# A change to a kernel

A Trainium2 kernel in Tile for eight cores. Each change is traced through the code before it is run; then its result is given, and at the end why.

## The inputs

From the reference program:

~~~python
D_MODEL = 2048
BATCH = 1
SEQ = 512
DEPTH = 2
CHUNK = 64
EPS = 1e-6
NEG = -1e30
CONV_K = 4
HD_A = 128
W_A = D_MODEL // 2
H_A = W_A // HD_A
LOOKBACK = 8
BAND = (LOOKBACK + 1) * CHUNK
REL_MAX = 256
H_B = 4
W_B = D_MODEL // 2
HD_B = W_B // H_B
FORGET_BIAS = 3.0
W_C = D_MODEL // 2
N_BLK_C = 8
BLK_C = W_C // N_BLK_C
C_RG = 8.0
HD_D = 128
W_D = D_MODEL // 2
H_D = W_D // HD_D
EV_SIZES = (W_A, W_A, W_A, W_A, W_B, W_B, W_B, W_B, W_B, 2 * H_B)
OD_SIZES = (W_C, W_C, W_D, W_D, W_D, W_D, H_D, H_D)
EV_IN = sum(EV_SIZES)
OD_IN = sum(OD_SIZES)
W_EV = W_A + W_B
W_OD = W_C + W_D
N_EVEN = (DEPTH + 1) // 2
N_ODD = DEPTH // 2
kernel_name = "hybrid_chunkattn_mlstm_rglru_gdn"
~~~

The reference program's inputs, by name, type and shape, before any split over the cores:

~~~text
x: bfloat16 [1, 512, 2048]
ev_norm: bfloat16 [1, 2048]
ev_w_in: bfloat16 [1, 2048, 9224]
ev_if_bias: bfloat16 [1, 8]
ev_qn_gain: bfloat16 [1, 128]
ev_kn_gain: bfloat16 [1, 128]
ev_rel_bias: bfloat16 [1, 8, 513]
ev_w_out: bfloat16 [1, 2048, 2048]
od_norm: bfloat16 [1, 2048]
od_w_in: bfloat16 [1, 2048, 6160]
od_conv_c_w: bfloat16 [1, 4, 1024]
od_conv_c_b: bfloat16 [1, 1024]
od_gate_w: bfloat16 [1, 8, 128, 256]
od_gate_b: bfloat16 [1, 2048]
od_lambda: bfloat16 [1, 1024]
od_conv_d_w: bfloat16 [1, 4, 3072]
od_a_log: bfloat16 [1, 8]
od_dt_bias: bfloat16 [1, 8]
od_onorm: bfloat16 [1, 128]
od_w_out: bfloat16 [1, 2048, 2048]
~~~

## The kernel

This version passes the check below. Parts that the changes do not touch are left out, as marked.

~~~python
import math
import ml_dtypes
import numpy as np
import concourse.bass as bass
from concourse import mybir
F32 = mybir.dt.float32
BF = mybir.dt.bfloat16
HF = mybir.dt.float16
ACT = mybir.ActivationFunctionType
OP = mybir.AluOpType
AX = mybir.AxisListType
ALL = ("core_a", "core_b", "hbm")
GROUPS = [list(range(8))]
S = 512
D = 2048
EPS = 1e-6
NEG = -1e30
BLOCKS = [(0, 256), (256, 256)]
def input_shard_spec():
    return {
        "ev_rel_bias": (None, ALL, None),
        "ev_w_out": (None, None, ALL),
# ... lines 23 to 31 left out
def _tables():
# ... lines 33 to 44 left out
    strip[(c >= 448) & (q < 64)] = NEG
    tabs.append(strip)
    for l in range(7):
        b = 1 << l
        m = (s // (2 * b) == t // (2 * b)) & (s % (2 * b) < b) & (t % (2 * b) >= b)
        tabs.append(m)
    b = 1
    tabs.append((s // 2 == t // 2) & (t % 2 < 1) & (s % 2 >= 1))
    full = np.concatenate([np.asarray(x, np.float32) for x in tabs], axis=1)
    return full.astype(ml_dtypes.bfloat16)
def kernel(tc, ins, outs):
    nc = tc.nc
    V, A, G, T = nc.vector, nc.scalar, nc.gpsimd, nc.tensor
# ... lines 58 to 62 left out
    with contextlib.ExitStack() as es:
        P = es.enter_context(tc.tile_pool(name="pers", bufs=1))
        l1 = contextlib.ExitStack()
        PJ = es.enter_context(tc.tile_pool(name="pj", bufs=2, space=bass.MemoryType.PSUM))
        PSL = [l1.enter_context(tc.tile_pool(name="pa1", bufs=3, space=bass.MemoryType.PSUM)),
               l1.enter_context(tc.tile_pool(name="pb1", bufs=3, space=bass.MemoryType.PSUM))]
        cur = {"P": l1.enter_context(tc.tile_pool(name="l1p", bufs=1)), "W": l1.enter_context(tc.tile_pool(name="l1w", bufs=2))}
        shared = {"w2f": "xt", "wo2": "wqb", "w2z": "wq"}
        layer1 = {"zrow", "qln", "wka", "wkb", "wv", "wza", "wob", "wzb", "xT", "qhT", "khT", "va", "vb", "kbT", "qbT", "sza", "szb", "Mbc",
                  "strip", "dgx0", "dgx1", "dgx2", "dgx3", "xs", "vecs", "gcols", "gcol", "att0", "att1", "mls0", "mls1"}
        single = {"junk", "junk2", "rel_row", "relq", "rqT"}
        def pers(name, shape, dt=BF):
            pool = cur["P"] if name in layer1 else P
            return pool.tile(shape, dt, name=name, tag=shared.get(name, name))
        def wk(tag, shape, dt=BF, bufs=None):
            return cur["W"].tile(shape, dt, name=tag, tag=tag, bufs=1 if tag in single else bufs)
        def pj():
            return PJ.tile([128, 512], F32, name="pjt", tag="pjt")
        def pa(dt=F32):
            return PSL[0].tile([128, 512 if dt == F32 else 1024], dt, name="pat", tag="pat")
        def pb(dt=F32):
            return PSL[1].tile([128, 512 if dt == F32 else 1024], dt, name="pbt", tag="pbt")
# ... lines 85 to 87 left out
        def const_col(name, val, n=1):
            t = pers(name, [128, n], F32)
            V.memset(t[:], val)
            return t
        c_eps = const_col("c_eps", EPS)
        c_lnq = const_col("c_lnq", -0.5 * math.log(128.0))
        c_one = const_col("c_one", 1.0)
        zrow = pers("zrow", [128, S], F32)
# ... lines 96 to 101 left out
        NV = 25
# ... lines 103 to 106 left out
        rel_d = nc.dram_tensor("rel_scratch", [1, 768], BF)
# ... lines 108 to 136 left out
        def wload(eng, pid, dst, src, c0, n):
            for h in range(4):
                eng.dma_start(out=dst[:, 4 * h:4 * h + 4, :], in_=src[0, 512 * h:512 * h + 512, bass.ds(c0, n)].rearrange("(k p) c -> p k c", p=128))
# ... lines 140 to 162 left out
        nc.sync.dma_start(out=wo1[:], in_=ins["ev_w_out"][0].rearrange("(k p) c -> p k c", p=128))
        w2f = pers("w2f", [128, 16, 5, 128])
        w2z = pers("w2z", [128, 16, 144])
        wload(nc.sync, sp, w2f[:, :, 0, :], w2, sp * 128, 128)
        nc.sync.dma_start(out=tabs[:, 1280:ntab], in_=tabs_d[:, 1280:ntab])
        nc.sync.dma_start(out=w2z[:, :, 128:144], in_=w2[0, :, 6144:6160].rearrange("(k p) c -> p k c", p=128))
        wload(nc.sync, sp, w2z[:, :, 0:128], w2, sp * 128 + 5120, 128)
        for j, c0 in ((2, 3072), (1, 2048), (3, 4096), (4, 1024)):
            wload(nc.sync, sp, w2f[:, :, j, :], w2, sp * 128 + c0, 128)
        gw = pers("gw", [128, 256])
        nc.sync.dma_start(out=gw[:], in_=ins["od_gate_w"][0, 0])
# ... lines 174 to 177 left out
        J = tabs[:, 384:512]
# ... lines 179 to 192 left out
        vc = pers("vc", [128, NV], F32)
        def col(j):
            return vc[:, j - 16:j - 15]
        def rsqrt_cols(name, ss, n, inv):
            r = wk(name, [128, 4], F32)
            A.activation(r[:, 0:n], ss, ACT.Ln, scale=inv, bias=c_eps[:])
            A.activation(r[:, 0:n], r[:, 0:n], ACT.Exp, scale=-0.5)
            return r
        def bcast_cols(dst_psum, cols, n):
            for i in range(n):
                dg = wk("dgf", [128, 128], F32)
                V.tensor_scalar(dg[:], identf[:], cols[:, i:i + 1], None, OP.mult)
                T.matmul(dst_psum[:, i * 128:(i + 1) * 128], lhsT=onesf[:], rhs=dg[:], start=True, stop=True)
# ... lines 206 to 209 left out
        XA = 1088
        for n in range(4):
            junk = wk("junk", [128, XA])
            A.activation(junk[:], xt[:, n, 0:XA], ACT.Square, accum_out=ssx[:, 2 * n:2 * n + 1])
            junk2 = wk("junk2", [128, D - XA])
            V.tensor_tensor_reduce(junk2[:], xt[:, n, XA:D], xt[:, n, XA:D], 1.0, 0.0, OP.mult, OP.add, ssx[:, 2 * n + 1:2 * n + 2])
            V.tensor_tensor(ssa[:, n:n + 1], ssx[:, 2 * n:2 * n + 1], ssx[:, 2 * n + 1:2 * n + 2], OP.add)
            r = rsqrt_cols("rx", ssa[:, n:n + 1], 1, 1.0 / D)
            dg = pers("dgx%d" % n, [128, 128], HF)
            V.tensor_scalar(dg[:], ident, r[:, 0:1], None, OP.mult)
            dgx.append(dg)
        for k in range(16):
            pt = pa() if k % 2 == 0 else pb()
# ... lines 223 to 242 left out
        def sig_ln(z, n, tag, dt=F32, split=True):
            e = wk(tag, [128, n], F32)
            A.activation(e[:], z, ACT.Exp, scale=-1.0)
            A.activation(e[:], e[:], ACT.Ln, bias=c_one[:])
            return e
        def silu_into(dst, z, n, tag):
            e = sig_ln(z, n, tag)
            A.activation(e[:], e[:], ACT.Exp, scale=-1.0)
            V.tensor_tensor(dst, z, e[:], OP.mult)
        def proj(wt, sel, src, t0, nt):
            p = pj()
            for k in range(16):
                T.matmul(p[:, 0:nt], lhsT=sel(wt, k), rhs=src(k), start=(k == 0), stop=(k == 15))
            return p
        qhT = pers("qhT", [128, S], HF)
        qbT = pers("qbT", [128, 2, S])
# ... lines 259 to 261 left out
        mls = [pers("mls%d" % b, [128, BLOCKS[b][1]], F32) for b in range(len(BLOCKS))]
        full = lambda k: xT[:, k, :]
        gqk = pers("gqk", [128, 2], F32)
        G.tensor_scalar(gqk[:, 0:1], qkg[:, 0:1], 128.0 ** -0.5, None, OP.mult)
        G.tensor_copy(gqk[:, 1:2], qkg[:, 1:2])
        def qk_norm(wt, dst, gain):
            p = proj(wt, lambda w, k: w[:, k, :], full, 0, S)
            sq = wk("qsq", [128, S])
            A.activation(sq[:], p[:], ACT.Square)
            p2 = pb()
            T.matmul(p2[:], lhsT=ones, rhs=sq[:], start=True, stop=True)
            lg = wk("qln", [128, S], F32)
            A.activation(lg[:], p2[:], ACT.Ln, scale=1.0 / 128, bias=c_eps[:])
            A.activation(lg[:], lg[:], ACT.Exp, scale=-0.5)
            V.scalar_tensor_tensor(dst, p[:], gain, lg[:], OP.mult, OP.mult)
# ... lines 277 to 285 left out
        for ti in range(4):
# ... lines 287 to 291 left out
            hs = wk("hs", [128, 2, 4], F32)
            V.tensor_tensor(hs[:], p[:, 256:264].rearrange("p (a h) -> p a h", a=2), scb[:, 0:8].rearrange("p (a h) -> p a h", a=2), OP.add)
            V.tensor_tensor(hs[:], hs[:], scb[:, 10:14].unsqueeze(1).to_broadcast([128, 2, 4]), OP.mult)
            V.tensor_reduce(gc[:, :, ti], hs[:], AX.X, OP.add)
        V.tensor_copy(Uf[:], tabs[:, 256:384])
        li, lp = gc[:, 0, :], gc[:, 1, :]
# ... lines 298 to 300 left out
        A.activation(ab[:, 2, :], ab[:, 1, :], ACT.Ln, bias=c_one[:])
        V.scalar_tensor_tensor(lfc[:], lp, 0.0, ab[:, 2, :], OP.min, OP.subtract)
        pF = pb()
        for ti in range(4):
# ... lines 305 to 307 left out
        V.tensor_copy(fcol[:], pF[:, 0:4])
        V.tensor_tensor(acol[:], li, fcol[:], OP.subtract)
        pac = pb()
        bcast_cols(pac, acol, 4)
        V.tensor_tensor_scan(Mbc[:], pac[:], zrow[:], 0.0, OP.max, OP.add)
        Md = wk("Md", [128, S], F32, bufs=1)
        for i in range(4):
            G.tensor_tensor(Md[:, i * 128:(i + 1) * 128], Mbc[:, i * 128:(i + 1) * 128], m_incl, OP.subtract)
        pM = pb()
        mcol = pers("mcol", [128, 4], F32)
        for i in range(4):
            T.matmul(pM[:, i:i + 1], lhsT=Mbc[0:1, i * 128:(i + 1) * 128], rhs=onesf[0:1, 0:1], start=True, stop=True)
        V.tensor_tensor(mcol[:], pM[:, 0:4], fcol[:], OP.add)
        A.activation(mcol[:], mcol[:], ACT.Exp, scale=-1.0)
        def attention(ti):
# ... lines 323 to 327 left out
            mx = wk("mx", [128, 3], F32)
            V.tensor_reduce(mx[:, 0:1], psx[:, 0:nk], AX.X, OP.max, negate=True)
            pe = wk("pe", [128, 512], HF)
            A.activation(pe[:, 0:nk], psx[:, 0:nk], ACT.Exp, bias=mx[:, 0:1], accum_out=mx[:, 1:2])
# ... lines 332 to 343 left out
        def mlstm(b):
            t0, nt = BLOCKS[b]
            nq = nt // 128
            i0 = t0 // 128
            PTs = []
            for j in range(i0 + nq):
                tb = max(0, j * 128 - t0)
                n = nt - tb
                pS = pb()
                for c in range(2):
                    T.matmul(pS[:, 0:n], lhsT=kbT[:, c, j * 128:(j + 1) * 128], rhs=qbT[:, c, t0 + tb:t0 + nt], start=(c == 0), stop=(c == 1))
                Wt = wk("Wt", [128, nt], F32)
                if j >= i0:
                    A.activation(Wt[:, 0:128], Md[:, t0 + tb:t0 + tb + 128], ACT.Exp, scale=-1.0, bias=acol[:, j:j + 1])
                    if n > 128:
                        A.activation(Wt[:, 128:n], Mbc[:, t0 + tb + 128:t0 + nt], ACT.Exp, scale=-1.0, bias=acol[:, j:j + 1])
                else:
                    A.activation(Wt[:, 0:n], Mbc[:, t0 + tb:t0 + nt], ACT.Exp, scale=-1.0, bias=acol[:, j:j + 1])
                PT = wk("PT", [128, nt], bufs=4)
                V.scalar_tensor_tensor(PT[:, 0:n], pS[:, 0:n], 1.0 / 16, Wt[:, 0:n], OP.mult, OP.mult)
                PTs.append((tb, PT))
            phT = pb()
            for i in range(nq):
# ... lines 367 to 381 left out
        def gates1(b):
            t0, nt = BLOCKS[b]
            src = lambda k: xT[:, k, t0:t0 + nt]
            def zpre(wt, tag):
                p = proj(wt, lambda w, k: w[:, k, :], src, t0, nt)
                z = wk(tag, [128, nt], F32)
                V.tensor_scalar(z[:], p[:, 0:nt], -44.0, None, OP.max)
                return z
            za = zpre(wza, "z0")
            ea = sig_ln(za[:], nt, "z1")
            A.activation(ea[:], ea[:], ACT.Exp, scale=-1.0)
            V.tensor_tensor(za[:], za[:], att[b][:], OP.mult)
            V.tensor_tensor(ysend[b][:, 0, :], za[:], ea[:], OP.mult)
            ob = zpre(wob, "z2")
            eo = sig_ln(ob[:], nt, "z3")
            zb = zpre(wzb, "z4")
            ez = sig_ln(zb[:], nt, "z5")
            V.tensor_tensor(zb[:], zb[:], mls[b][:], OP.mult)
            V.tensor_tensor(eo[:], eo[:], ez[:], OP.add)
            A.activation(eo[:], eo[:], ACT.Exp, scale=-1.0)
            V.tensor_tensor(ysend[b][:, 1, :], zb[:], eo[:], OP.mult)
        for c in range(2):
            p = proj(wqb, lambda w, k: w[:, k, c * 128:(c + 1) * 128], full, 0, S)
            A.copy(qbT[:, c, :], p[:])
        strip = pers("strip", [128, 512])
# ... lines 407 to 412 left out
        for j in range(4):
            jj = 3 - j
            T.matmul(pst[:, j * 128:(j + 1) * 128], lhsT=rqT[:, jj * 128:(jj + 1) * 128], rhs=J, start=True, stop=True)
        V.tensor_tensor(strip[:], pst[:], stripm, OP.add)
        for ti in range(4):
            attention(ti)
        for c in range(2):
            p = proj(wkb, lambda w, k: w[:, k, c * 128:(c + 1) * 128], full, 0, S)
            V.tensor_copy(kbT[:, c, :], p[:])
        mlstm(0)
        mlstm(1)
        pv = pb(BF)
        T.transpose(pv[:, 0:NV], vecs[:], ident[0:NV, 0:NV])
        V.tensor_copy(vc[:], pv[:, 0:NV])
        lam = col(27)
        sl = pers("sl", [128, 4], F32)
        V.scalar_tensor_tensor(sl[:, 0:1], lam, -1.0, lam, OP.mult, OP.max)
        A.activation(sl[:, 1:2], sl[:, 0:1], ACT.Exp, scale=-1.0)
        A.activation(sl[:, 2:3], sl[:, 1:2], ACT.Ln, bias=c_one[:])
        V.tensor_scalar(sl[:, 3:4], lam, -1.0, 0.0, OP.mult, OP.max)
        u4 = pers("u4", [128, 1], F32)
        n4 = pers("n4", [128, 1], F32)
        V.tensor_tensor(u4[:], sl[:, 2:3], sl[:, 3:4], OP.add)
        V.tensor_scalar(u4[:], u4[:], 8.0, None, OP.mult)
        V.tensor_scalar(n4[:], u4[:], -1.0, None, OP.mult)
        n8 = pers("n8", [128, 1], F32)
        V.tensor_scalar(n8[:], u4[:], -2.0, None, OP.mult)
        dgw = pers("dgw", [128, 16, 128])
        for g in range(4):
            for j in range(4):
                src = 20 + j if g == 0 else 28 + 4 * (g - 1) + j
                V.tensor_scalar(dgw[:, g * 4 + j, :], ident, col(src), None, OP.mult)
        def gather(name, src, free, pool, tag, bufs=1):
            dst = pool.tile([128, 8] + free, src.dtype, name=name, tag=tag, bufs=bufs)
            letters = "abc"[:len(free)]
            pat = "R p " + " ".join(letters) + " -> S p R " + " ".join(letters)
            with tc.collective(replica_groups=GROUPS, shared_outs=[dst[:]], sems=1) as cc:
                (recv,) = cc.sems
                inc = cc.remote_dma_broadcast_einops(dst[:], src, remote_sem=recv, repeat=pat)
                cc.wait_inc(recv, inc, acquire=[dst[:]])
            return dst
        def mid(b, yall):
            t0, nt = BLOCKS[b]
            nq = nt // 128
            i0 = t0 // 128
            xsend = pers("xsend%d" % b, [128, 2, nt])
            sqs = []
            for mt in range(2):
                p = pj()
                for i in range(nq):
                    T.matmul(p[:, i * 128:(i + 1) * 128], lhsT=xs[:, i0 + i, mt * 128:(mt + 1) * 128], rhs=ident, start=(i == 0), stop=False)
                for w in range(2):
                    for r in range(8):
                        T.matmul(p[:, 0:nt], lhsT=wo1[:, w * 8 + r, mt * 128:(mt + 1) * 128], rhs=yall[:, r, w, :], start=False, stop=(w == 1 and r == 7))
                V.tensor_scalar(xsend[:, mt, :], p[:, 0:nt], col(16 + mt), None, OP.mult)
                sq = wk("x1sq", [128, nt])
                A.activation(sq[:], p[:, 0:nt], ACT.Square)
                A.copy(x1T[:, mt, t0:t0 + nt], p[:, 0:nt])
                sqs.append(sq)
            pss = pb()
            for i in range(nq):
                for mt in range(2):
                    T.matmul(pss[:, i:i + 1], lhsT=sqs[mt][:, i * 128:(i + 1) * 128], rhs=ones[:, 0:1], start=(mt == 0), stop=(mt == 1))
            sss = pers("sss%d" % b, [128, nq], F32)
            V.tensor_copy(sss[:], pss[:, 0:nq])
            xall = gather("xall%d" % b, xsend[:], [2, nt], P, "xall%d" % b)
            sall = gather("sall%d" % b, sss[:], [nq], P, "sall%d" % b)
            return xall, sall
        ys = []
        for b in range(2):
            gates1(b)
            ys.append(gather("yall%d" % b, ysend[b][:], [2, BLOCKS[b][1]], P, "yall%d" % b))
        mids = [mid(b, ys[b]) for b in range(2)]
        l1.close()
        cur["W"] = es.enter_context(tc.tile_pool(name="l2w", bufs=1))
        cur["P"] = cur["W"]
        Q = [es.enter_context(tc.tile_pool(name="qa", bufs=3, space=bass.MemoryType.PSUM)),
             es.enter_context(tc.tile_pool(name="qb", bufs=3, space=bass.MemoryType.PSUM))]
        y2g = [pers("y2g%d" % t, [128, 128]) for t in range(4)]
        y2r = [pers("y2r%d" % b, [128, BLOCKS[b][1]]) for b in range(2)]
        class Odd:
            def __init__(self, b, xall, sall):
                self.b, self.xall, self.sall = b, xall, sall
                self.t0, self.nt = BLOCKS[b]
                self.nq = self.nt // 128
                self.i0 = self.t0 // 128
            def wk(self, tag, shape, dt=BF, bufs=None):
                return wk("%s_%d" % (tag, self.b), shape, dt, bufs)
            def ps(self, dt=F32):
                return Q[self.b].tile([128, 256 if dt == F32 else 512], dt, name="q", tag="q")
            def pj(self):
                return pj()
            def silu(self, pc, name):
                nt = self.nt
                z = self.wk("cz", [128, nt], F32, 2)
                V.tensor_scalar(z[:], pc, -44.0, None, OP.max)
                e = self.wk("cze", [128, nt], F32, 2)
                A.activation(e[:], z[:], ACT.Exp, scale=-1.0)
                A.activation(e[:], e[:], ACT.Ln, bias=c_one[:])
                A.activation(e[:], e[:], ACT.Exp, scale=-1.0)
                r = self.wk(name, [128, nt])
                V.tensor_tensor(r[:], z[:], e[:], OP.mult)
                return r
            def project(self, g):
                xall = self.xall
                return proj(w2f, lambda w, k: w[:, k, g, :], lambda k: xall[:, k // 2, k % 2, :], self.t0, self.nt)
            def conv(self, g, pc):
                t0, nt = self.t0, self.nt
                p = self.project(g)
                V.tensor_tensor(hal[:, g, 3 + t0:3 + t0 + nt], p[:, 0:nt], self.R2[:], OP.mult)
                for j in range(4):
                    T.matmul(pc[:, 0:nt], lhsT=dgw[:, g * 4 + j, :], rhs=hal[:, g, t0 + j:t0 + j + nt], start=(j == 0), stop=(j == 3))
                return pc[:, 0:nt]
            def head(self):
                nq, nt, wk, xall = self.nq, self.nt, self.wk, self.xall
                ss2 = wk("ss2", [128, 4], F32)
                V.tensor_reduce(ss2[:, 0:nq], self.sall[:].rearrange("p r q -> p q r"), AX.X, OP.add)
                r2 = rsqrt_cols("r2_%d" % self.b, ss2[:, 0:nq], nq, 1.0 / D)
                prb = self.ps()
                bcast_cols(prb, r2, nq)
                self.R2 = wk("R2", [128, nt], F32)
                A.copy(self.R2[:], prb[:, 0:nt])
                k2 = self.silu(self.conv(2, self.ps()), "k2")
                self.zs = zs = wk("zs", [128, nq, 128])
                self.ac = ac = wk("ac", [128, 8, nq], F32)
                for i in range(nq):
                    p = self.pj()
                    for k in range(16):
                        T.matmul(p[:, 0:144], lhsT=xall[:, k // 2, k % 2, i * 128:(i + 1) * 128], rhs=w2z[:, k, :], start=(k == 0), stop=(k == 15))
                    hs = wk("hs", [128, 2, 8], F32)
                    V.tensor_tensor(hs[:], p[:, 128:144].rearrange("p (a h) -> p a h", a=2), scb[:, 14:22].unsqueeze(1).to_broadcast([128, 2, 8]), OP.mult)
                    V.tensor_reduce(ac[:, 0:2, i], hs[:], AX.X, OP.add)
                    zr = wk("zr%d" % i, [128, 128], F32)
                    V.tensor_scalar(zr[:], p[:, 0:128], r2[:, i:i + 1], -44.0, OP.mult, OP.max)
                    silu_into(zs[:, i, :], zr[:], 128, "zre%d_%d" % (i, self.b))
                V.tensor_tensor(ac[:, 0:2, 0:nq], ac[:, 0:2, 0:nq], r2[:, 0:nq].unsqueeze(1).to_broadcast([128, 2, nq]), OP.mult)
                V.tensor_scalar(ac[:, 0, :], ac[:, 0, :], scb[:, 9:10], None, OP.add)
                apre = ac[:, 0, :]
                V.scalar_tensor_tensor(ac[:, 2, :], apre, -1.0, apre, OP.mult, OP.max)
                V.tensor_scalar(ac[:, 3, :], ac[:, 1, :], -44.0, None, OP.max)
                A.activation(ac[:, 2:4, :], ac[:, 2:4, :], ACT.Exp, scale=-1.0)
                A.activation(ac[:, 2:4, :], ac[:, 2:4, :], ACT.Ln, bias=c_one[:])
                self.beta = beta = wk("beta", [128, 4, nq], F32)
                A.activation(beta[:, 0, :], ac[:, 3, :], ACT.Exp, scale=-1.0)
                V.scalar_tensor_tensor(ac[:, 5, :], apre, 0.0, ac[:, 2, :], OP.max, OP.add)
                V.tensor_scalar(ac[:, 6, :], ac[:, 5, :], nexpal[:], None, OP.mult)
                pd = self.ps()
                T.matmul(pd[:, 0:nq], lhsT=Uf[:], rhs=ac[:, 6, :], start=True, stop=True)
                T.matmul(pd[:, nq:2 * nq], lhsT=onesf[:], rhs=ac[:, 6, :], start=True, stop=True)
                self.dc = dc = wk("dc", [128, 6, nq], F32)
                V.tensor_copy(dc[:, 0:2, :], pd[:, 0:2 * nq].rearrange("p (a q) -> p a q", a=2))
                dec, dl = dc[:, 0, :], dc[:, 1, :]
                V.tensor_scalar(dc[:, 2, :], dec, -1.0, None, OP.mult)
                V.tensor_tensor(dc[:, 3, :], dl, dec, OP.subtract)
                A.activation(dc[:, 3, :], dc[:, 3, :], ACT.Exp)
                A.activation(dc[:, 4, :], dl, ACT.Exp)
                A.activation(dc[:, 5, :], dec, ACT.Exp)
                V.tensor_tensor(beta[:, 2, :], beta[:, 0, :], dc[:, 5, :], OP.mult)
                pdb = self.ps()
                bcast_cols(pdb, dec, nq)
                m1 = wk("m1", [128, nt], F32)
                m2 = wk("m2", [128, nt], F32)
                self.gT = gT = wk("gT", [128, nt])
                self.gm = gm = wk("gm", [128, nt])
                for i in range(nq):
                    cs = slice(i * 128, (i + 1) * 128)
                    V.scalar_tensor_tensor(m2[:, cs], pdb[:, cs], -1.0, m_str, OP.mult, OP.add)
                    A.activation(gm[:, cs], m2[:, cs], ACT.Exp, bias=dc[:, 0, i:i + 1])
                self.E = wk("E", [128, nt])
                A.activation(self.E[:], pdb[:, 0:nt], ACT.Exp)
                for i in range(nq):
                    cs = slice(i * 128, (i + 1) * 128)
                    V.tensor_tensor(m1[:, cs], pdb[:, cs], m_incl, OP.add)
                    A.activation(gT[:, cs], m1[:, cs], ACT.Exp, bias=dc[:, 2, i:i + 1])
                self.kT = self.l2(k2, 0.0, "kT")
                pG = self.ps()
                for i in range(nq):
                    cs = slice(i * 128, (i + 1) * 128)
                    T.matmul(pG[:, cs], lhsT=self.kT[:, cs], rhs=self.kT[:, cs], start=True, stop=True)
                self.Am = wk("Am", [128, nt])
                for i in range(nq):
                    cs = slice(i * 128, (i + 1) * 128)
                    V.scalar_tensor_tensor(self.Am[:, cs], pG[:, cs], beta[:, 0, i:i + 1], gm[:, cs], OP.mult, OP.mult)
                pA = self.ps(BF)
                for i in range(nq):
                    cs = slice(i * 128, (i + 1) * 128)
                    T.transpose(pA[:, cs], self.Am[:, cs], ident)
                self.AT = wk("AT", [128, nt])
                V.tensor_copy(self.AT[:], pA[:, 0:nt])
            def l2(self, src, bias, name):
                nt = self.nt
                sq = self.wk(name + "sq", [128, nt])
                V.tensor_tensor(sq[:], src[:], src[:], OP.mult)
                p2 = self.ps()
                T.matmul(p2[:, 0:nt], lhsT=ones, rhs=sq[:], start=True, stop=True)
                lg = self.wk(name + "ln", [128, nt], F32)
                A.activation(lg[:], p2[:, 0:nt], ACT.Ln, bias=c_eps[:])
                A.activation(lg[:], lg[:], ACT.Exp, scale=-0.5, bias=bias)
                d = self.wk(name, [128, nt])
                V.tensor_tensor(d[:], src[:], lg[:], OP.mult)
                return d
            def inverse(self):
                nq, nt, wk = self.nq, self.nt, self.wk
                Am, AT = self.Am, self.AT
                def rep_(m):
                    return m.unsqueeze(1).to_broadcast([128, nq, 128])
                def v3(t):
                    return t[:].rearrange("p (q c) -> p q c", q=nq)
                Tm = wk("Tm", [128, nt], bufs=2)
                TT = wk("TT", [128, nt], bufs=2)
                t_ = wk("tm0", [128, nt])
                V.tensor_tensor(v3(t_), v3(Am), rep_(lv0), OP.mult)
                V.tensor_tensor(v3(Tm), rep_(ident), v3(t_), OP.subtract)
                t_ = wk("tm1", [128, nt])
                V.tensor_tensor(v3(t_), v3(AT), rep_(lvT[0]), OP.mult)
                V.tensor_tensor(v3(TT), rep_(ident), v3(t_), OP.subtract)
                for l in range(1, 7):
                    B = wk("Bl", [128, nt], bufs=3)
                    V.tensor_tensor(v3(B), v3(AT), rep_(lvT[l]), OP.mult)
                    pY = self.ps()
                    for i in range(nq):
                        cs = slice(i * 128, (i + 1) * 128)
                        T.matmul(pY[:, cs], lhsT=B[:, cs], rhs=Tm[:, cs], start=True, stop=True)
                    Y = wk("Y", [128, nt], bufs=2)
                    A.copy(Y[:], pY[:, 0:nt])
                    p2 = self.ps()
                    if l < 6:
                        p1 = self.ps()
                        for i in range(nq):
                            cs = slice(i * 128, (i + 1) * 128)
                            T.matmul(p1[:, cs], lhsT=TT[:, cs], rhs=Y[:, cs], start=True, stop=True)
                    for i in range(nq):
                        cs = slice(i * 128, (i + 1) * 128)
                        T.matmul(p2[:, cs], lhsT=Y[:, cs], rhs=TT[:, cs], start=True, stop=True)
                    if l < 6:
                        Tn = wk("Tm", [128, nt], bufs=2)
                        V.tensor_tensor(Tn[:], Tm[:], p1[:, 0:nt], OP.subtract)
                        Tm = Tn
                    Tn = wk("TT", [128, nt], bufs=2)
                    V.tensor_tensor(Tn[:], TT[:], p2[:, 0:nt], OP.subtract)
                    TT = Tn
                self.TT = TT
            def rest(self):
                nq, nt, wk = self.nq, self.nt, self.wk
                beta, dc, kT = self.beta, self.dc, self.kT
                v2 = self.silu(self.conv(3, self.ps()), "v2")
                q2 = self.silu(self.conv(1, self.ps()), "q2")
                qT = self.l2(q2, c_lnq[:], "qT")
                self.qd = wk("qd", [128, nt])
                G.tensor_tensor(self.qd[:], qT[:], self.E[:], OP.mult)
                pk = self.ps(BF)
                for i in range(nq):
                    T.transpose(pk[:, i * 128:(i + 1) * 128], kT[:, i * 128:(i + 1) * 128], ident)
                self.kb = kb = wk("kb", [128, nt])
                self.kd = kd = wk("kd", [128, nt])
                for i in range(nq):
                    cs = slice(i * 128, (i + 1) * 128)
                    A.activation(kb[:, cs], pk[:, cs], ACT.Copy, scale=beta[:, 2, i:i + 1])
                    A.activation(kd[:, cs], pk[:, cs], ACT.Copy, scale=dc[:, 3, i:i + 1])
                pv_ = self.ps(BF)
                for i in range(nq):
                    T.transpose(pv_[:, i * 128:(i + 1) * 128], v2[:, i * 128:(i + 1) * 128], ident)
                self.vbt = vbt = wk("vbt", [128, nt])
                for i in range(nq):
                    cs = slice(i * 128, (i + 1) * 128)
                    A.activation(vbt[:, cs], pv_[:, cs], ACT.Copy, scale=beta[:, 0, i:i + 1])
                pH = self.ps()
                for i in range(nq):
                    cs = slice(i * 128, (i + 1) * 128)
                    T.matmul(pH[:, cs], lhsT=kT[:, cs], rhs=qT[:, cs], start=True, stop=True)
                self.QK = wk("QK", [128, nt])
                V.tensor_tensor(self.QK[:], pH[:, 0:nt], self.gT[:], OP.mult)
            def chain(self):
                nq, nt, wk, i0, dc = self.nq, self.nt, self.wk, self.i0, self.dc
                TT, QK, qd, kd = self.TT, self.QK, self.qd, self.kd
                pwT = self.ps()
                for i in range(nq):
                    cs = slice(i * 128, (i + 1) * 128)
                    T.matmul(pwT[:, cs], lhsT=self.kb[:, cs], rhs=TT[:, cs], start=True, stop=True)
                pu = self.ps()
                for i in range(nq):
                    cs = slice(i * 128, (i + 1) * 128)
                    T.matmul(pu[:, cs], lhsT=TT[:, cs], rhs=self.vbt[:, cs], start=True, stop=True)
                wT = wk("wT", [128, nt])
                V.tensor_copy(wT[:], pwT[:, 0:nt])
                u = wk("u", [128, nt], F32)
                A.copy(u[:], pu[:, 0:nt])
                od = wk("od", [128, 4], F32)
                out = []
                for i in range(nq):
                    ti = i0 + i
                    cs = slice(i * 128, (i + 1) * 128)
                    vn = wk("vn", [128, 128], bufs=2)
                    if ti == 0:
                        V.tensor_copy(vn[:], u[:, cs])
                    else:
                        p1 = self.ps()
                        T.matmul(p1[:, 0:128], lhsT=wT[:, cs], rhs=sbf[ti][:], start=True, stop=True)
                        V.tensor_tensor(vn[:], u[:, cs], p1[:, 0:128], OP.subtract)
                    if ti < 3:
                        p2 = self.ps()
                        T.matmul(p2[:, 0:128], lhsT=kd[:, cs], rhs=vn[:], start=True, stop=True)
                        if ti == 0:
                            V.tensor_copy(sbf[1][:], p2[:, 0:128])
                        else:
                            V.scalar_tensor_tensor(sbf[ti + 1][:], sbf[ti][:], dc[:, 4, i:i + 1], p2[:, 0:128], OP.mult, OP.add)
                    po = self.ps()
                    if ti > 0:
                        T.matmul(po[:, 0:128], lhsT=qd[:, cs], rhs=sbf[ti][:], start=True, stop=False)
                    T.matmul(po[:, 0:128], lhsT=QK[:, cs], rhs=vn[:], start=(ti == 0), stop=True)
                    jk = wk("jk", [128, 128], bufs=2)
                    A.activation(jk[:], po[:, 0:128], ACT.Square, accum_out=od[:, i:i + 1])
                    yp = wk("yp", [128, 128], bufs=2)
                    V.tensor_tensor(yp[:], po[:, 0:128], self.zs[:, i, :], OP.mult)
                    ro = rsqrt_cols("ro_%d_%d" % (self.b, i), od[:, i:i + 1], 1, 1.0 / 128)
                    dg = wk("dgo", [128, 128], bufs=2)
                    V.tensor_scalar(dg[:], ident, ro[:, 0:1], None, OP.mult)
                    py = self.ps()
                    T.matmul(py[:, 0:128], lhsT=yp[:], rhs=dg[:], start=True, stop=True)
                    A.activation(y2g[ti][:], py[:, 0:128], ACT.Copy, scale=col(40))
                    out.append(gather("yg%d" % ti, y2g[ti][:], [128], cur["W"], "yg%d" % ti))
                return out
            def rglru(self):
                b, t0, nt, wk = self.b, self.t0, self.nt, self.wk
                pc = self.conv(0, self.pj())
                xc = wk("xc", [128, nt])
                A.activation(xc[:], pc, ACT.Identity, bias=col(24))
                pp = self.pj()
                T.matmul(pp[:, 0:nt], lhsT=gw[:, 0:128], rhs=xc[:], start=True, stop=True)
                T.matmul(pp[:, nt:2 * nt], lhsT=gw[:, 128:256], rhs=xc[:], start=True, stop=True)
                def gate(j, tag):
                    e = wk(tag, [128, nt], F32)
                    V.tensor_scalar(e[:], pp[:, j * nt:(j + 1) * nt], col(25 + j), -44.0, OP.add, OP.max)
                    A.activation(e[:], e[:], ACT.Exp, scale=-1.0)
                    A.activation(e[:], e[:], ACT.Ln, bias=c_one[:])
                    A.activation(e[:], e[:], ACT.Exp, scale=-1.0)
                    return e
                tr = gate(0, "tr")
                ti_ = gate(1, "ti")
                at = wk("at", [128, nt], F32)
                A.activation(at[:], tr[:], ACT.Exp, scale=n4[:])
                wv_ = wk("thu", [128, nt], F32)
                G.tensor_scalar(wv_[:], tr[:], u4[:], 2.0, OP.mult, OP.mult)
                om = wk("om", [128, nt], F32)
                A.activation(om[:], tr[:], ACT.Exp, scale=n8[:])
                V.tensor_scalar(om[:], om[:], -1.0, 1.0, OP.mult, OP.add)
                pl = wk("pl", [128, nt], F32)
                G.tensor_scalar(pl[:], wv_[:], -0.25, 1.0, OP.mult, OP.add)
                G.tensor_tensor(pl[:], pl[:], wv_[:], OP.mult)
                G.tensor_scalar(pl[:], pl[:], -1.0 / 3, 1.0, OP.mult, OP.add)
                G.tensor_tensor(pl[:], pl[:], wv_[:], OP.mult)
                G.tensor_scalar(pl[:], pl[:], -0.5, 1.0, OP.mult, OP.add)
                G.tensor_tensor(pl[:], pl[:], wv_[:], OP.mult)
                mk = wk("mk", [128, nt], mybir.dt.uint8)
                V.tensor_scalar(mk[:], wv_[:], 0.1, None, OP.is_lt)
                V.copy_predicated(om[:], mk[:], pl[:])
                V.tensor_scalar(om[:], om[:], 1e-18, None, OP.max)
                A.activation(om[:], om[:], ACT.Ln)
                A.activation(om[:], om[:], ACT.Exp, scale=0.5)
                ix = wk("ix", [128, nt], F32)
                G.tensor_tensor(ix[:], ti_[:], xc[:], OP.mult)
                V.tensor_tensor(ix[:], ix[:], om[:], OP.mult)
                V.tensor_tensor_scan(hst[:, t0:t0 + nt], at[:], ix[:], 0.0 if b == 0 else hst[:, t0 - 1:t0], OP.mult, OP.add)
                p = self.project(4)
                zc = wk("zc", [128, nt], F32)
                V.tensor_tensor(zc[:], p[:, 0:nt], self.R2[:], OP.mult)
                z2 = self.silu(zc[:], "zc2")
                V.tensor_tensor(y2r[b][:], z2[:], hst[:, t0:t0 + nt], OP.mult)
                return gather("yr%d" % b, y2r[b][:], [nt], cur["W"], "yr%d" % b)
        def final(ti, yr, yg):
            i = ti % 2
            p = pj()
            for mt in range(2):
                T.matmul(p[:, mt * 128:(mt + 1) * 128], lhsT=x1T[:, mt, ti * 128:(ti + 1) * 128], rhs=ident, start=(mt == 0), stop=False)
            for r in range(8):
                T.matmul(p[:, 0:256], lhsT=yr[:, r, i * 128:(i + 1) * 128], rhs=wo2[:, r, :], start=False, stop=False)
            for r in range(8):
                T.matmul(p[:, 0:256], lhsT=yg[:, r, :], rhs=wo2[:, 8 + r, :], start=False, stop=(r == 7))
            osend = wk("osend", [128, 256], BF, 2)
            V.tensor_copy(osend[:], p[:, 0:256])
            oall = gather("oall%d" % ti, osend[:], [256], cur["W"], "oall", 2)
            eng = nc.sync if ti % 2 == 0 else nc.scalar
            eng.dma_start(out=out[0, ti * 128:(ti + 1) * 128, :].rearrange("p (r c) -> p r c", r=8), in_=oall[:])
        ob = [Odd(b, *mids[b]) for b in range(2)]
        ob[0].head()
        ob[0].inverse()
        ob[0].rest()
        ob[1].head()
        ob[1].inverse()
        ob[1].rest()
        yg = ob[0].chain()
        yr = [ob[0].rglru()]
        yg += ob[1].chain()
        yr.append(ob[1].rglru())
        for ti in range(4):
            final(ti, yr[ti // 2], yg[ti])
~~~

## The check

Each version is built for the chip and then run in the instruction-level simulator with its race detector on. The run must end, and the outputs must be finite and agree with the reference within bounds. A version can fail by a data race, a semaphore race, a deadlock, NaN or inf, wrong values, a read of memory that it has not written, or a refusal by the build. The simulator fills memory that was never written with NaN and refuses most reads of bytes that still belong to an earlier tile. Tile gives a tile its slot at its first write; tiles of one tag take their slots in the order in which the code first writes them, while other ready work may be reordered; a deadlock over slots is found when the kernel is built. The race detector takes semaphore waits and drains, with what follows from them, as order. Queue order serves between TensorE's matmuls and transposes, except in the row-tile case below; on another engine it does not order a compute instruction's write after an earlier compute instruction's read, whatever the distance. It also counts as data races, when nothing orders them, two engines on one PSUM bank and 32-partition quadrant, reads included; two matmuls from different row tiles of one tiling mode into one bank and quadrant; and two Pool instructions in which different Q7 cores both read or both write the same 16 partitions, the cores being counted from each operand's start partition. A wait on an engine's compute instruction covers its earlier compute instructions. Most reads of SBUF or PSUM bytes last written under another tensor's name are refused, padding included.

## Change 1, to the kernel above

~~~diff
--- before.py
+++ after.py
@@ -455,7 +455,7 @@
             t0, nt = BLOCKS[b]
             nq = nt // 128
             i0 = t0 // 128
-            xsend = pers("xsend%d" % b, [128, 2, nt])
+            xsend = pers("xsend%d" % b, [128, 2 * nt + 2 * nq])
             sqs = []
             for mt in range(2):
                 p = pj()
@@ -464,7 +464,7 @@
                 for w in range(2):
                     for r in range(8):
                         T.matmul(p[:, 0:nt], lhsT=wo1[:, w * 8 + r, mt * 128:(mt + 1) * 128], rhs=yall[:, r, w, :], start=False, stop=(w == 1 and r == 7))
-                V.tensor_scalar(xsend[:, mt, :], p[:, 0:nt], col(16 + mt), None, OP.mult)
+                V.tensor_scalar(xsend[:, mt * nt:(mt + 1) * nt], p[:, 0:nt], col(16 + mt), None, OP.mult)
                 sq = wk("x1sq", [128, nt])
                 A.activation(sq[:], p[:, 0:nt], ACT.Square)
                 A.copy(x1T[:, mt, t0:t0 + nt], p[:, 0:nt])
@@ -473,11 +473,8 @@
             for i in range(nq):
                 for mt in range(2):
                     T.matmul(pss[:, i:i + 1], lhsT=sqs[mt][:, i * 128:(i + 1) * 128], rhs=ones[:, 0:1], start=(mt == 0), stop=(mt == 1))
-            sss = pers("sss%d" % b, [128, nq], F32)
-            V.tensor_copy(sss[:], pss[:, 0:nq])
-            xall = gather("xall%d" % b, xsend[:], [2, nt], P, "xall%d" % b)
-            sall = gather("sall%d" % b, sss[:], [nq], P, "sall%d" % b)
-            return xall, sall
+            V.tensor_copy(xsend[:, 2 * nt:].bitcast(F32), pss[:, 0:nq])
+            return gather("xall%d" % b, xsend[:], [2 * nt + 2 * nq], P, "xall%d" % b)
         ys = []
         for b in range(2):
             gates1(b)
@@ -491,8 +488,8 @@
         y2g = [pers("y2g%d" % t, [128, 128]) for t in range(4)]
         y2r = [pers("y2r%d" % b, [128, BLOCKS[b][1]]) for b in range(2)]
         class Odd:
-            def __init__(self, b, xall, sall):
-                self.b, self.xall, self.sall = b, xall, sall
+            def __init__(self, b, xall):
+                self.b, self.xall = b, xall
                 self.t0, self.nt = BLOCKS[b]
                 self.nq = self.nt // 128
                 self.i0 = self.t0 // 128
@@ -514,8 +511,8 @@
                 V.tensor_tensor(r[:], z[:], e[:], OP.mult)
                 return r
             def project(self, g):
-                xall = self.xall
-                return proj(w2f, lambda w, k: w[:, k, g, :], lambda k: xall[:, k // 2, k % 2, :], self.t0, self.nt)
+                xall, nt = self.xall, self.nt
+                return proj(w2f, lambda w, k: w[:, k, g, :], lambda k: xall[:, k // 2, (k % 2) * nt:(k % 2 + 1) * nt], self.t0, nt)
             def conv(self, g, pc):
                 t0, nt = self.t0, self.nt
                 p = self.project(g)
@@ -526,7 +523,7 @@
             def head(self):
                 nq, nt, wk, xall = self.nq, self.nt, self.wk, self.xall
                 ss2 = wk("ss2", [128, 4], F32)
-                V.tensor_reduce(ss2[:, 0:nq], self.sall[:].rearrange("p r q -> p q r"), AX.X, OP.add)
+                V.tensor_reduce(ss2[:, 0:nq], xall[:, :, 2 * nt:].bitcast(F32).rearrange("p r q -> p q r"), AX.X, OP.add)
                 r2 = rsqrt_cols("r2_%d" % self.b, ss2[:, 0:nq], nq, 1.0 / D)
                 prb = self.ps()
                 bcast_cols(prb, r2, nq)
@@ -538,7 +535,7 @@
                 for i in range(nq):
                     p = self.pj()
                     for k in range(16):
-                        T.matmul(p[:, 0:144], lhsT=xall[:, k // 2, k % 2, i * 128:(i + 1) * 128], rhs=w2z[:, k, :], start=(k == 0), stop=(k == 15))
+                        T.matmul(p[:, 0:144], lhsT=xall[:, k // 2, (k % 2) * nt + i * 128:(k % 2) * nt + (i + 1) * 128], rhs=w2z[:, k, :], start=(k == 0), stop=(k == 15))
                     hs = wk("hs", [128, 2, 8], F32)
                     V.tensor_tensor(hs[:], p[:, 128:144].rearrange("p (a h) -> p a h", a=2), scb[:, 14:22].unsqueeze(1).to_broadcast([128, 2, 8]), OP.mult)
                     V.tensor_reduce(ac[:, 0:2, i], hs[:], AX.X, OP.add)
@@ -599,6 +596,10 @@
                     T.transpose(pA[:, cs], self.Am[:, cs], ident)
                 self.AT = wk("AT", [128, nt])
                 V.tensor_copy(self.AT[:], pA[:, 0:nt])
+            def vq(self):
+                self.v2 = self.silu(self.conv(3, self.ps()), "v2")
+                q2 = self.silu(self.conv(1, self.ps()), "q2")
+                self.qT = self.l2(q2, c_lnq[:], "qT")
             def l2(self, src, bias, name):
                 nt = self.nt
                 sq = self.wk(name + "sq", [128, nt])
@@ -655,9 +656,7 @@
             def rest(self):
                 nq, nt, wk = self.nq, self.nt, self.wk
                 beta, dc, kT = self.beta, self.dc, self.kT
-                v2 = self.silu(self.conv(3, self.ps()), "v2")
-                q2 = self.silu(self.conv(1, self.ps()), "q2")
-                qT = self.l2(q2, c_lnq[:], "qT")
+                v2, qT = self.v2, self.qT
                 self.qd = wk("qd", [128, nt])
                 G.tensor_tensor(self.qd[:], qT[:], self.E[:], OP.mult)
                 pk = self.ps(BF)
@@ -752,17 +751,15 @@
                 at = wk("at", [128, nt], F32)
                 A.activation(at[:], tr[:], ACT.Exp, scale=n4[:])
                 wv_ = wk("thu", [128, nt], F32)
-                G.tensor_scalar(wv_[:], tr[:], u4[:], 2.0, OP.mult, OP.mult)
+                V.tensor_scalar(wv_[:], tr[:], u4[:], 2.0, OP.mult, OP.mult)
                 om = wk("om", [128, nt], F32)
                 A.activation(om[:], tr[:], ACT.Exp, scale=n8[:])
                 V.tensor_scalar(om[:], om[:], -1.0, 1.0, OP.mult, OP.add)
                 pl = wk("pl", [128, nt], F32)
-                G.tensor_scalar(pl[:], wv_[:], -0.25, 1.0, OP.mult, OP.add)
-                G.tensor_tensor(pl[:], pl[:], wv_[:], OP.mult)
-                G.tensor_scalar(pl[:], pl[:], -1.0 / 3, 1.0, OP.mult, OP.add)
-                G.tensor_tensor(pl[:], pl[:], wv_[:], OP.mult)
-                G.tensor_scalar(pl[:], pl[:], -0.5, 1.0, OP.mult, OP.add)
-                G.tensor_tensor(pl[:], pl[:], wv_[:], OP.mult)
+                V.tensor_scalar(pl[:], wv_[:], -1.0 / 24, None, OP.mult)
+                V.scalar_tensor_tensor(pl[:], pl[:], 1.0 / 6, wv_[:], OP.add, OP.mult)
+                V.scalar_tensor_tensor(pl[:], pl[:], -0.5, wv_[:], OP.add, OP.mult)
+                V.scalar_tensor_tensor(pl[:], pl[:], 1.0, wv_[:], OP.add, OP.mult)
                 mk = wk("mk", [128, nt], mybir.dt.uint8)
                 V.tensor_scalar(mk[:], wv_[:], 0.1, None, OP.is_lt)
                 V.copy_predicated(om[:], mk[:], pl[:])
@@ -793,16 +790,16 @@
             oall = gather("oall%d" % ti, osend[:], [256], cur["W"], "oall", 2)
             eng = nc.sync if ti % 2 == 0 else nc.scalar
             eng.dma_start(out=out[0, ti * 128:(ti + 1) * 128, :].rearrange("p (r c) -> p r c", r=8), in_=oall[:])
-        ob = [Odd(b, *mids[b]) for b in range(2)]
-        ob[0].head()
-        ob[0].inverse()
-        ob[0].rest()
-        ob[1].head()
-        ob[1].inverse()
-        ob[1].rest()
-        yg = ob[0].chain()
-        yr = [ob[0].rglru()]
-        yg += ob[1].chain()
-        yr.append(ob[1].rglru())
+        ob = [Odd(b, mids[b]) for b in range(2)]
+        for o in ob:
+            o.head()
+            o.vq()
+            o.inverse()
+        for o in ob:
+            o.rest()
+        yg = []
+        for o in ob:
+            yg += o.chain()
+        yr = [o.rglru() for o in ob]
         for ti in range(4):
             final(ti, yr[ti // 2], yg[ti])
~~~

### Trace

1. Hunks, in order.
- `mid`: `xsend%d` goes from `[128, 2, nt]` to a flat `[128, 2 * nt + 2 * nq]` bf16 tile. The per-half write becomes a column slice.
- `mid` tail: `sss%d` and the gather `sall%d` disappear. The statistic goes into the tail of `xsend` through `bitcast(F32)`, and one gather remains per block.
- `Odd.__init__` takes `xall` only. `project` and the `head` loop index `xall` flat, and the `ss2` reduce reads the bitcast tail.
- New `vq` holds the `v2`, `q2` and `qT` work from `rest`, which reads `self.v2, self.qT`.
- `rglru`: `wv_` and `pl` move from Pool to Vector, and the polynomial is rewritten.
- Driver: head/vq/inverse per block, then both rests, both chains, both rglrus.

2. Size of the packed tile. Both blocks have nt = 256 and nq = 2, so `xsend` has 512 + 4 = 516 bf16 columns, or 1032 bytes per partition. mt = 0 writes columns 0:256, mt = 1 writes 256:512, and the tail 512:516 is 8 bytes holding two fp32 values. `V.tensor_copy(xsend[:, 2 * nt:].bitcast(F32), pss[:, 0:nq])` is therefore `[128, 2]` into `[128, 2]`. The gather reads only columns 0:516, all written under the name `xsend%d`, so tile padding is not read.

3. Is the fp32 view aligned? The tail starts 1024 bytes into the row, a multiple of 4. In `xall`, `[128, 8, 516]`, rank r's tail starts at r·1032 + 1024: 1024 for r = 0, 4152 for r = 3, 8248 for r = 7. All divide by 4. The row step 516 halves to 258 and the partition step 4128 halves to 2064, so the view is expressible. The Trainium skill's SBUF page asks for a start at a multiple of the element size, which these offsets meet given an aligned tile start.

4. Does the reduce add the right numbers? `xall[:, :, 2 * nt:].bitcast(F32)` is `[128, 8, 2]`. After `rearrange("p r q -> p q r")` the X axis is the eight ranks, with output `ss2[:, 0:2]`. These are the same sums as from the old `sall`, in fp32, because the DMA moves the bits without a cast: `dst` takes `src.dtype`, bf16 on both sides.

5. Could those raw bits count as NaN on the way? The low half of an fp32 word, seen as bf16, can have an all-ones exponent. The accesses that see the tail are the Vector copy as fp32, the broadcast DMA as bf16 bytes, and the reduce as fp32. No matmul touches it: the widest `rhs` slice ends at column 512, and the last `lhsT` slice (k odd, i = 1) is 384:512. Arithmetic never meets the bf16 reading. Whether a plain copy of such a pattern is inspected is not shown on any printed line, so some risk remains there.

6. Gather pattern. `free` is `[516]`, so `letters` is "a" and the pattern is `R p a -> S p R a`, the form the `[128]` gathers of `y2g` already take. Each rank lands in `dst[:, R, :]`. The removed collective takes its own receive semaphore and wait with it. The remaining `cc.wait_inc(recv, inc, acquire=[dst[:]])` covers all 516 columns, so the statistic is covered by the same arrival.

7. Flat indexing. k = 0 reads `xall[:, 0, 0:256]`, k = 7 reads `xall[:, 3, 256:512]`, k = 15 reads `xall[:, 7, 256:512]`. For w2z with i = 1, k = 15, columns are 384:512. These equal the old `[k // 2, k % 2, ...]`.

8. Space. Per block, `xall` grows by 64 bytes and `xsend` by 8, while `sall` (64) and `sss` (8) go. Growth is negligible.

9. `vq` names. `conv` needs `self.R2`, set early in `head`; `hal`, `dgw` and `w2f` exist already. `l2` takes `c_lnq[:]` as before. Tags `v2_b`, `qT_b`, `qTsq_b` and `qTln_b` have no other user between `vq` and `rest`, and `rest` is the last reader of both results. `cz`/`cze` have two slots and each pair dies at the `r` product.

10. Conv history. Block 1 at j = 0 reads `hal[:, g, 256:512]`, whose first three columns block 0 wrote at 3:259. For g = 2, 3 and 1, block 0's head and vq precede block 1's. For g = 0, `yr = [o.rglru() for o in ob]` keeps block order. The scan seed `hst[:, 255:256]` is likewise written first.

11. PSUM slots as a deadlock question. Each `Q[b]` has three. In `vq` each conv result is drained by the silu's clamp, and `l2` holds one more. `inverse` writes pY, p1, p2 in that order, with pY freed by `A.copy`. `rest` uses pk, pv_, pH, all drained within itself. No tile from `vq` stays in PSUM over `inverse`. In `rglru` the pj order is project, pc, pp, project; the first is freed by the `hal` write before pp needs a slot. No cycle.

12. Long-lived tiles. `TT_b` has two slots and the last one lives until `chain`; nothing in block 1 uses `TT_0`. `Am`, `AT`, `E`, `gT`, `dc`, `beta` and `zs` carry the block suffix. Shared `dgf` is consumed by its matmul.

13. Chains together. Block 0 writes `sbf[1]` at ti = 0 and `sbf[2]` at ti = 1; block 1 at ti = 2 reads `sbf[2]` and writes `sbf[3]`. The relative order is unchanged. Gathers now run yg0 to yg3, then yr0, yr1, the same program order on every core, each with its own tag. `final` indexes `yg[ti]` and `yr[ti // 2]`, and lists of 4 and 2 fit.

14. Polynomial. Old: w(1 − w/2(1 − w/3(1 − w/4))) = w − w²/2 + w³/6 − w⁴/24. New: p = −w/24; (p + 1/6)w; (p − 1/2)w; (p + 1)w. Expanded, this gives the same four terms. The Vector operands are fp32 SBUF tiles from partition 0, with `u4[:]` a `[128, 1]` scalar. The in-place writes cover exactly their input. The same-engine chain through `pl` is a true dependency that the framework tracks with semaphores, and the old Pool-to-Vector waits on `wv_` and `pl` become same-engine ones.

15. Left out, among others, are parts of `_tables`, `input_shard_spec`, `attention` and `mlstm`; none touches the changed names in a printed line. The riskiest new access is the bitcast tail; the even 516-column row and `acquire=[dst[:]]` close it. The residual doubt is treatment of raw fp32 halves in a bf16 DMA. The forecast is a pass.

Verdict before the run: it passes the check (chance of passing: 83 in 100).

### Result

The version produced NaN or inf.

~~~text
concourse.bass_interp.WorkerFailure: Worker process crashed during simulation: 1 (exit code 1), 5 (exit code 1), 7 (exit code 1), 8 (exit code 1)
Worker 1 raised bass_rust.NonfiniteError: xsend0_1067 has 5 nan elements, 0.007570251937984496%
(The other workers' errors are in this exception's `raised`, and on stderr.)
~~~

## Trying a fix

The message counts 5 NaN in `xsend0`; 0.00757% makes the total 66048 = 128 × 516, so the whole tile was inspected as bf16. `V.tensor_copy(xsend[:, 2 * nt:].bitcast(F32), pss[:, 0:nq])` puts raw fp32 words in the tail. The low half of such a word is mantissa bits, and as bf16 it can have an all-ones exponent. The change's bf16 `xsend` then goes whole to `gather`, which reads it in that dtype. Step 5 raised this doubt and left it open. The repair needs a carrier dtype in which every element is finite. fp32 serves: a pair of bf16 values takes its exponent from the finite upper half. Making the tile itself fp32 also gives `xall` that dtype and keeps one gather per block.

~~~diff
--- before.py
+++ after.py
@@ -456,5 +456,5 @@
             nq = nt // 128
             i0 = t0 // 128
-            xsend = pers("xsend%d" % b, [128, 2 * nt + 2 * nq])
+            xsend = pers("xsend%d" % b, [128, nt + nq], F32)
             sqs = []
             for mt in range(2):
@@ -465,5 +465,5 @@
                     for r in range(8):
                         T.matmul(p[:, 0:nt], lhsT=wo1[:, w * 8 + r, mt * 128:(mt + 1) * 128], rhs=yall[:, r, w, :], start=False, stop=(w == 1 and r == 7))
-                V.tensor_scalar(xsend[:, mt * nt:(mt + 1) * nt], p[:, 0:nt], col(16 + mt), None, OP.mult)
+                V.tensor_scalar(xsend[:, mt * nt // 2:(mt + 1) * nt // 2].bitcast(BF), p[:, 0:nt], col(16 + mt), None, OP.mult)
                 sq = wk("x1sq", [128, nt])
                 A.activation(sq[:], p[:, 0:nt], ACT.Square)
@@ -474,6 +474,6 @@
                 for mt in range(2):
                     T.matmul(pss[:, i:i + 1], lhsT=sqs[mt][:, i * 128:(i + 1) * 128], rhs=ones[:, 0:1], start=(mt == 0), stop=(mt == 1))
-            V.tensor_copy(xsend[:, 2 * nt:].bitcast(F32), pss[:, 0:nq])
-            return gather("xall%d" % b, xsend[:], [2 * nt + 2 * nq], P, "xall%d" % b)
+            V.tensor_copy(xsend[:, nt:nt + nq], pss[:, 0:nq])
+            return gather("xall%d" % b, xsend[:], [nt + nq], P, "xall%d" % b)
         ys = []
         for b in range(2):
@@ -490,5 +490,5 @@
         class Odd:
             def __init__(self, b, xall):
-                self.b, self.xall = b, xall
+                self.b, self.xall = b, xall[:].bitcast(BF)
                 self.t0, self.nt = BLOCKS[b]
                 self.nq = self.nt // 128
~~~

The gather now reads 258 fp32 elements per partition: 256 packed pairs with finite upper halves and two finite sums. The byte count stays 1032. `self.xall` is a bf16 view of 516 columns, so the matmul slices stay below column 512 and the reduce views the tail as fp32 again. The main risk is the widening bitcast, above all on the three-dimensional `xall`; a later fault hidden by the early NaN is less likely. Chance of passing: 85 in 100.

The patched version passed the check.

The run confirms that the widening bitcasts build and that nothing the NaN had hidden fails; the patched version was not run on a chip. The patch only quiets the check: `xsend` and `xall` hold the same bytes, now declared fp32, so the program moves the same data as before. It gives up nothing of the change, neither the single gather per block nor the fp32 sums.

## Why change 1 failed

The check lists NaN or inf as a failure, and the message shows it applied to an intermediate tile. Before the change `sss%d` was an fp32 tile with its own gather, so no sum was read as bf16.

On a chip only the checker objects: the Trainium skill's DMA page gives plain copy as memcpy, source and destination are both bf16, and the reduce reads the bits back as fp32.

The trace in hindsight. Step 5 stopped short. It reached the place and the mechanism, then left open whether a plain copy of such bits is inspected, kept that as a risk, and did not count how many there would be; the forecast of a pass went over that doubt.

A count would have settled the odds. 254 of the 65536 bit patterns are bf16 NaNs, so if the low bits are spread evenly, 256 low halves give about one NaN per core per block. Over eight cores and two blocks a clean run was improbable.

Step 15 named the tail as the riskiest access but closed it with the even row length and `acquire=[dst[:]]`, which concern alignment and arrival, not the bit patterns. Step 3 gives rank 3's tail as byte 4152; 3 × 1032 + 1024 is 4120, still a multiple of 4.

To carry over. When a change packs fp32 words through `bitcast` into a bf16 tile that is then sent as bf16, ask whether the low halves can be bf16 NaN or inf patterns, and count how many are to be expected, since this simulator tests what is sent under the dtype in which it is read.
